# A change to a kernel

A Trainium2 kernel in raw Bass. Each change is traced through the code before it is run; then its result is given, and at the end why.

## The inputs

From the reference program:

~~~python
D_MODEL = 1024
BATCH = 1
SEQ = 512
DEPTH = 2
F32 = jnp.float32
N_BRANCH = 4
ROPE_THETA = 500000.0
NORM_EPS = 1e-6
Q_BLOCK = 128
NEG_INF = -1e30
GDN_HEADS = 4
GDN_DK = 64
GDN_DV = 64
GDN_CONV = 4
GDN_CHUNK = 64
MLA_HEADS = 4
MLA_Q_LORA = 256
MLA_KV_LORA = 128
MLA_NOPE = 64
MLA_ROPE = 32
MLA_DV = 64
RWKV_HEADS = 4
RWKV_DH = 64
RWKV_DECAY_LORA = 64
RWKV_AAA_LORA = 64
RWKV_GATE_LORA = 128
RWKV_GN_EPS = 64e-5
DSA_HEADS = 4
DSA_DH = 64
IDX_HEADS = 8
IDX_DH = 64
IDX_TOPK_MAX = 256
D_FF = 4 * D_MODEL
GDN_QKV = 2 * GDN_HEADS * GDN_DK + GDN_HEADS * GDN_DV
GDN_SPLITS = (GDN_QKV, GDN_HEADS, GDN_HEADS, GDN_HEADS * GDN_DV)
MLA_SPLITS = (MLA_Q_LORA, MLA_KV_LORA, MLA_ROPE)
RWKV_W = RWKV_HEADS * RWKV_DH
RWKV_SPLITS = (RWKV_W, RWKV_W, RWKV_W, RWKV_DECAY_LORA, RWKV_AAA_LORA, RWKV_GATE_LORA)
DSA_W = DSA_HEADS * DSA_DH
DSA_SPLITS = (IDX_HEADS * IDX_DH, IDX_DH, IDX_HEADS, DSA_W, DSA_W, DSA_W)
GATE_SPLITS = (D_MODEL,) * N_BRANCH
~~~

The reference program's inputs, by name, type and shape:

~~~text
x: float32 [1, 512, 1024]
positions: int32 [1, 512]
mix_norm_g: float32 [2, 1024]
w_in: float32 [2, 1024, 7920]
gdn_conv_w: float32 [2, 4, 768]
gdn_a_log: float32 [2, 4]
gdn_dt_bias: float32 [2, 4]
gdn_norm_g: float32 [2, 64]
mla_q_norm_g: float32 [2, 256]
mla_kv_norm_g: float32 [2, 128]
mla_w_uq: float32 [2, 256, 384]
mla_w_ukv: float32 [2, 128, 512]
rwkv_mu: float32 [2, 1024]
rwkv_w0: float32 [2, 256]
rwkv_w_w2: float32 [2, 64, 256]
rwkv_a0: float32 [2, 256]
rwkv_w_a2: float32 [2, 64, 256]
rwkv_w_g2: float32 [2, 128, 256]
rwkv_k_k: float32 [2, 256]
rwkv_k_a: float32 [2, 256]
rwkv_r_k: float32 [2, 4, 64]
rwkv_ln_w: float32 [2, 256]
rwkv_ln_b: float32 [2, 256]
w_out_gdn: float32 [2, 256, 1024]
w_out_mla: float32 [2, 256, 1024]
w_out_rwkv: float32 [2, 256, 1024]
w_out_dsa: float32 [2, 256, 1024]
w_o: float32 [2, 1024, 1024]
mlp_norm_g: float32 [2, 1024]
w_up: float32 [2, 1024, 4096]
w_down: float32 [2, 4096, 1024]
final_norm_g: float32 [1024]
~~~

## The kernel

This version passes the check below. Parts that the changes do not touch are left out, as marked.

~~~python
from contextlib import ExitStack
import numpy as np
import concourse.bass as bass
from concourse import mybir
ALU = mybir.AluOpType
ACT = mybir.ActivationFunctionType
F32 = mybir.dt.float32
F32R = mybir.dt.float32r
I32 = mybir.dt.int32
AX_X = mybir.AxisListType.X
P = 128
T = 512
D = 1024
L = 2
KT = D // P
TT = T // P
C = 64
NC = T // C
H = 4
# ... lines 20 to 29 left out
LEVELS = (2, 4, 8, 16, 32)
GDN0, MLA0, RWK0, DSA0, GATE0 = 0, 1032, 1448, 2472, 3824
SLOT = 10 * P
RING = 3
SPLIT = 2
QUARTERS = 4
def unit_list():
    u = [("rw", i) for i in range(8)] + [("misc", i) for i in range(2)]
# ... lines 38 to 45 stand in the diff
    for q in range(QUARTERS + 1):
        if q < QUARTERS:
            u += [("up", 8 * q + i) for i in range(8)]
        if q >= 1:
            u += [("down", q - 1, i) for i in range(8)]
    return u
UNITS = unit_list()
NU = len(UNITS)
CONST = {}
def _constants():
# ... lines 56 to 67 left out
    parts.append(("first", -1.0 * level(1).T))
    for s in LEVELS:
        parts.append((f"level{s}", level(s)))
    parts.append(("causal", np.where(n[None, :] <= n[:, None], 0.0, NEG)))
# ... lines 72 to 81 left out
    rot_d = rotate(16, 0, C)
    dup = np.zeros((P, P))
# ... lines 84 to 95 left out
    at, cols = 0, []
# ... lines 97 to 101 left out
    return np.ascontiguousarray(np.concatenate(cols, axis=1))
# ... lines 103 to 112 left out
def build(nc, x_in, pos_in, wstream, par_in, const_in, tabs, x_dram, out):
    ctx = ExitStack()
    with ctx:
        def sb(name, shape, dt=F32):
            return ctx.enter_context(nc.sbuf_tensor(name, shape, dt))
        def sem(name):
            return ctx.enter_context(nc.semaphore(name))
        h_hi = sb("h_hi", [P, KT, T], F32R)
        h_lo = sb("h_lo", [P, KT, T], F32R)
        mg = sb("mg", [P, KT, T])
        ring = sb("ring", [P, RING, SLOT])
        w_hi = sb("w_hi", [P, SPLIT, KT, P], F32R)
        w_lo = sb("w_lo", [P, SPLIT, KT, P], F32R)
        consts = sb("consts", [P, NCONST])
        par = sb("par", [P, NPAR])
        yo = sb("yo", [P, 2, 2, T])
        misc = sb("misc", [P, 2, T])
# ... lines 130 to 141 left out
        parts = sb("parts", [P, 4, KT, T], F32R)
        def ar(q, shape, at=0):
            n = int(np.prod(shape))
            v = arena[:, q * T + at:q * T + at + n]
            if len(shape) == 1:
                return v
            names = " ".join("abcd"[:len(shape)])
            return v.rearrange(f"p ({names}) -> p {names}", **{k: s for k, s in zip("abcd", shape)})
        xT = ar(AQ - KT, (KT, T))
        def cst(name):
            a, w = CONST[name]
            return consts[:, a:a + w]
        def pr(name, i=None):
            a, w = PAR[name]
            return par[:, a:a + w] if i is None else par[:, a + i:a + i + 1]
        bank_a = [ctx.enter_context(nc.psum_tensor(f"bank_a{i}", [P, T], F32)) for i in range(4)]
        bank_v = [ctx.enter_context(nc.psum_tensor(f"bank_v{i}", [P, T], F32)) for i in range(4)]
        S, per = {}, {}
        def ev(name, n):
            S[name] = sem(name)
            per[name] = n
# ... lines 163 to 174 stand in the diff
        tab_m_here = sem("tab_m_here")
        out_done = sem("out_done")
        dve_step = sem("dve_step")
        act_step = sem("act_step")
        for name, n in (
            ("split_hi", NU), ("split_lo", NU),
            ("n_sq", 16), ("n_var", 2), ("n_rec", 2), ("n_rs", 2), ("n_g", 16), ("n_hi", 16), ("n_h", 16),
            ("x_t", 0), ("o_tok", 0), ("tab", 0), ("tab_sin", 0), ("tab_arg", 0), ("init", 0),
# ... lines 183 to 186 left out
            ("r_mean", 2), ("r_sq2", 1), ("r_gv", 2), ("r_gr", 1), ("r_gs", 1), ("r_out", 1),
# ... lines 188 to 191 left out
            ("g_wt", 2), ("g_u", TT), ("g_ws", NC), ("g_s", NC), ("g_o", NC),
            ("g_sq2", 1), ("g_gv", 2), ("g_gr", 1), ("g_gs", 1), ("g_out", 1),
            ("misc_in", 2), ("ab_in", 1),
            ("d_in", 8), ("d_vf", 2), ("d_v", 2), ("d_ik", 2), ("d_rot", 8), ("d_sc", 24), ("d_acc", 24), ("d_bias", 4),
            ("d_ss", 16), ("d_p", 16), ("d_pn", 16), ("d_pt", 16), ("d_o", 16), ("d_kz", 2),
            ("m_in", 2), ("m_sq", 1), ("m_nv", 2), ("m_rec", 1), ("m_rs", 1), ("m_c", 1), ("m_q", 4), ("m_k", 4), ("m_v", 2),
# ... lines 198 to 203 left out
        def at(l, name, k):
            return l * per[name] + k
# ... lines 206 to 210 left out
            def next(self, pool, done):
                i = self.used[pool] % 4
                self.used[pool] += 1
                sem_, value = self.reader[pool][i]
                self.counts[done] = self.counts.get(done, 0) + 1
                self.reader[pool][i] = (S[done], self.counts[done])
                return (bank_a if pool == "a" else bank_v)[i], sem_, value
# ... lines 218 to 220 left out
            def next(self):
                self.n += 1
                return self.n
            def bank(self):
                return self.banks[(self.n - 1) % 4]
        def own_half(view, parts, i):
            return view.rearrange("p (f x c) -> p f x c", f=2, x=parts)[:, :, i, :]
        def merges_to(g):
            return sum(UNITS[i % NU][0] == "merge" for i in range(g))
        block = ctx.enter_context(nc.Block())
        R = dict(
            rw=ar(0, (4, T + 1)), rm=ar(9, (8, T)), sw=ar(5, (2, T)), cs=ar(7, (2, T)), a=ar(35, (2, T)), g=ar(29, (2, T)),
            p=ar(17, (2, T)), pi=ar(19, (2, T)), pe=ar(21, (2, T)), kk=ar(23, (2, T)), tmp=ar(25, (2, T)),
            rt=ar(27, (2, T)), et=ar(0, (2, T)), bz=ar(31, (2, 2, T)), kz=ar(35, (2, 2, T)),
            bh=ar(39, (2, T)), kh=ar(41, (2, T)), bon=ar(43, (2, T)),
            e_tok=ar(17, (TT, 256)), v_tok=ar(19, (TT, 256)), b_tok=ar(21, (TT, 256)), k_tokz=ar(23, (TT, 2, 256)),
            u=ar(9, (M, P)), ark=ar(0, (M, P)), arb=ar(4, (M, P)), akk=ar(39, (M, P)),
            x_bd=ar(31, (M, P)), y_bd=ar(35, (M, P)), t_bd=ar(13, (M, P)),
            wt=ar(13, (2, T)), y1=ar(15, (TT, 256)), up=ar(17, (TT, 256)), o=ar(9, (2, T)), sq=ar(11, (2, T)),
        )
        G = dict(
            ci=mg[:, 0:6, :], zi=mg[:, 6:8, :], co=ar(31, (6, T)), z=ar(13, (2, T)), sig=ar(37, (6, T)), sq=ar(0, (4, T)), rs=ar(15, (4, T)),
            egc=ar(15, (2, T)), ers=ar(17, (2, T)), beta=ar(19, (2, T)), kb=ar(0, (2, T)), rt=ar(2, (2, T)), et=ar(4, (2, T)),
            bh=ar(21, (2, T)), vb=ar(23, (2, T)), kz=ar(25, (2, 2, T)), d=ar(7, (M, P)), u=ar(37, (M, P)), arb=ar(41, (M, P)),
            e_tok=ar(15, (TT, 256)), v_tok=ar(19, (TT, 256)), b_tok=ar(17, (TT, 256)),
            x_bd=ar(25, (M, P)), y_bd=ar(29, (M, P)), t_bd=ar(7, (M, P)),
            wt=ar(0, (2, T)), up=ar(4, (TT, 256)), o=ar(7, (2, T)), sq2=ar(9, (2, T)),
            g_wide=ar(41, (M * C,)), b_wide=ar(43, (M * C,)),
        )
        Dv = dict(
            rl=ar(0, (2, T)), sc=ar(2, (T,)), wk=ar(3, (T,)), gt=ar(4, (T,)), eq=ar(5, (T,)), cum=ar(6, (T,)), bias=ar(7, (TT, T)),
            ss=ar(11, (4, T)), iq=ar(15, (4, T)), q=ar(19, (2, T)), k=ar(21, (2, T)), vf=ar(23, (2, T)), pt=ar(23, (2, TT, P)),
# ... lines 253 to 259 stand in the diff
        xin = ar(0, (TT, D))
        xout = ar(0, (TT, D))
        mg_hi, mg_lo = parts[:, 0], parts[:, 1]
        up_hi = [parts[:, 0], parts[:, 2]]
        up_lo = [parts[:, 1], parts[:, 3]]
        relu = ar(32, (2, T))
        relu2 = ar(34, (2, T))
        squares = [ar(8, (KT, T)), ar(16, (KT, T))]
        POS = dict(i=ar(20, (T,)).bitcast(I32), f=ar(21, (T,)), ang=ar(22, (T,)), k=ar(23, (T,)), sin=ar(24, (2, T)), cos=ar(26, (2, T)),
                   red=ar(28, (2, T)))
# ... lines 270 to 284 stand in the diff
                    if l == 0:
                        sp.wait_ge(S["x_t"], 8)
# ... lines 287 to 294 stand in the diff
            sp.dma_start(out.rearrange("(t p) d -> p t d", p=P), xout).then_inc(out_done, 16)
            sp.wait_ge(out_done, 16)
        @block.gpsimd
        def _(pool):
            pool.dma_start(par[:], par_in[0]).then_inc(par_here, 16)
            for g in range(L * NU):
                l, u = divmod(g, NU)
                pool.wait_ge(S["split_hi"], g + 1)
                for half in range(2):
                    ks = slice(4 * half, 4 * half + 4)
                    raw = ring[:, g % RING, 4 * half * P:4 * (half + 1) * P].rearrange("p (k n) -> p k n", n=P)
                    ins = nc.gpsimd.tensor_tensor(w_lo[:, g % SPLIT, ks, :], raw, w_hi[:, g % SPLIT, ks, :].bitcast(F32), ALU.subtract)
                ins.then_inc(S["split_lo"], 1)
                if g == 3:
                    for i in range(2):
# ... lines 310 to 320 stand in the diff
                    pool.wait_ge(S["n_g"], at(l, "n_g", 16))
                    pool.dma_start(par[:], par_in[l + 1]).then_inc(par_here, 16)
        @block.tensor
        def _(pe):
            mm = nc.tensor.matmul
            banks = Banks()
            unit = [0]
            def begin_unit(want, l):
                g = unit[0]
                assert UNITS[g % NU] == want and g // NU == l, (UNITS[g % NU], want)
# ... lines 331 to 333 left out
            def split_product(g, b, hi, lo, sem_name=None, k0=0):
                s = g % SPLIT
                for k in range(KT):
                    if sem_name:
                        pe.wait_ge(S[sem_name], k0 + k + 1)
                    mm(b[:], w_hi[:, s, k, :], hi[:, k, :], start=k == 0, stop=False)
                    mm(b[:], w_hi[:, s, k, :], lo[:, k, :], start=False, stop=False)
                pe.wait_ge(S["split_lo"], g + 1)
                for k in range(KT):
                    ins = mm(b[:], w_lo[:, s, k, :], hi[:, k, :], start=False, stop=k == KT - 1)
                return ins
            def feat_group(want, l, hi, lo, pool, done, sem_name=None, k0=0):
                g = begin_unit(want, l)
                b, reader, emptied = banks.next(pool, done)
                pe.wait_ge(reader, emptied)
                split_product(g, b, hi, lo, sem_name, k0).then_inc(a_full if pool == "a" else v_full, 1)
            def norm_sum(n):
                b, reader, emptied = banks.next("v", "n_var")
                pe.wait_ge(reader, emptied)
                for k in range(KT):
# ... lines 354 to 378 stand in the diff
                        b, reader, emptied = banks.next("a", x + "_tok")
                        pe.wait_ge(reader, emptied)
                        for t2 in range(2):
                            for f in range(2):
                                c = t2 * 256 + f * P
                                t = 2 * half + t2
                                ins = nc.tensor.transpose(b[:, c:c + P], s[:, f, t * P:(t + 1) * P], cst("ident"))
                        ins.then_inc(a_full, 1)
            def pair_matrices(lz, rhs, x):
                for t in range(TT):
                    b, reader, emptied = banks.next("v", x + "_mat")
                    pe.wait_ge(reader, emptied)
                    for h in range(H):
                        ins = mm(b[:, h * P:(h + 1) * P], lz[:, h // 2, h % 2, t * P:(t + 1) * P],
                                 rhs[:, h // 2, t * P:(t + 1) * P], start=True, stop=True)
                    ins.then_inc(v_full, 1)
            def block_products(pool, done, t, lhs, rhs):
                b, reader, emptied = banks.next(pool, done)
                pe.wait_ge(reader, emptied)
                for h in range(H):
                    m = t * H + h
                    ins = mm(b[:, h * P:(h + 1) * P], lhs[:, m, :], rhs(m), start=True, stop=True)
                ins.then_inc(v_full if pool == "v" else a_full, 1)
            def of_pair(src):
                return lambda m: src[:, m // H, (m % H) // 2 * P:((m % H) // 2 + 1) * P]
# ... lines 404 to 440 left out
            def scan(l, x, V, fill):
                pe.wait_ge(S[x + "_s0"], at(l, x + "_s0", 1))
                pe.wait_ge(S[x + "_wt"], at(l, x + "_wt", 2))
                for c in range(NC):
# ... lines 445 to 460 left out
                    cols = [slice(h * C, (h + 1) * C) for h in range(H)]
# ... lines 462 to 475 left out
            def block_sums(l, need, k, src, tiles, done):
                pe.wait_ge(S[need], at(l, need, k))
                for i in range(tiles):
                    b, reader, emptied = banks.next("v", done)
                    pe.wait_ge(reader, emptied)
                    mm(b[:], cst("blocks"), src[:, i, :], start=True, stop=True).then_inc(v_full, 1)
            def attention(l, x, q_of, k_of, v, fill):
                steps = [(qt, h) for qt in range(TT) for h in range(H)]
                for i in range(len(steps) + 3):
                    if i < len(steps):
                        qt, h = steps[i]
                        b, reader, emptied = banks.next("v", x + "_ss")
                        pe.wait_ge(reader, emptied)
                        mm(b[:, 0:(qt + 1) * P], q_of(h, qt), k_of(h, (qt + 1) * P), start=True, stop=True).then_inc(v_full, 1)
                    if 2 <= i < len(steps) + 2:
                        j = i - 2
                        qt, h = steps[j]
                        b, reader, emptied = banks.next("a", x + "_pt")
                        pe.wait_ge(reader, emptied)
                        pe.wait_ge(S[x + "_pn"], at(l, x + "_pn", j + 1))
                        for k in range(qt + 1):
                            ins = nc.tensor.transpose(b[:, k * P:(k + 1) * P], V_ss(x)[:, j % 4, k * P:(k + 1) * P], cst("ident"))
                        ins.then_inc(a_full, 1)
                    if i >= 3:
                        j = i - 3
                        qt, h = steps[j]
                        b, reader, emptied = banks.next("v", x + "_o")
                        pe.wait_ge(reader, emptied)
                        pe.wait_ge(S[x + "_pt"], at(l, x + "_pt", j + 1))
                        rows = slice((h % 2) * C, (h % 2 + 1) * C)
                        for k in range(qt + 1):
                            ins = mm(b[rows, 0:P], v[:, k, h * C:(h + 1) * C], V_pt(x)[:, j % 2, k, :],
                                     start=k == 0, stop=k == qt)
                        ins.then_inc(v_full, 1)
                    fill(i)
            def V_ss(x):
# ... lines 512 to 520 stand in the diff
                    ins = nc.tensor.transpose(b[:, t * P:(t + 1) * P], xin[:, t, k * P:(k + 1) * P], cst("ident"))
                ins.then_inc(v_full, 1)
            for l in range(L):
                norm_sum(2 * l)
                rw = iter(range(8))
                def project_rw(count):
                    for _ in range(count):
                        i = next(rw)
                        if i == 0:
                            feat_group(("rw", i), l, h_hi, h_lo, "a", "r_in", "n_h", at(l, "n_h", 0))
                        else:
                            feat_group(("rw", i), l, h_hi, h_lo, "a", "r_in")
                def low_rank(weights, act_tile):
                    for f in range(2):
                        b, reader, emptied = banks.next("a", "r_lora")
                        pe.wait_ge(reader, emptied)
                        mm(b[:], weights[:, f * P:(f + 1) * P], act_tile, start=True, stop=True).then_inc(a_full, 1)
# ... lines 538 to 551 left out
                for t in range(TT):
                    ins = nc.tensor.transpose(b[:, t * P:(t + 1) * P], misc[:, 1, t * P:(t + 1) * P], cst("ident"))
                ins.then_inc(a_full, 1)
                feat_group(("gd", 0), l, h_hi, h_lo, "a", "g_in")
                block_sums(l, "r_bsq", 2, R["tmp"], 2, "r_bon")
                for i in range(1, 6):
                    feat_group(("gd", i), l, h_hi, h_lo, "a", "g_in")
# ... lines 559 to 569 left out
                through(l, "r", R, R["y1"])
                scan(l, "r", R, lambda c: None)
                feat_group(("gd", 6), l, h_hi, h_lo, "a", "g_z")
                block_sums(l, "r_o", NC, R["o"], 2, "r_mean")
                feat_group(("gd", 7), l, h_hi, h_lo, "a", "g_z")
                block_sums(l, "r_sq2", 1, R["sq"], 2, "r_gv")
                todo = list(range(4))
                def fill_r():
# ... lines 578 to 585 stand in the diff
                        b, reader, emptied = banks.next("a", "g_feat")
                        pe.wait_ge(reader, emptied)
                        for t in range(TT):
                            m = t * H + 2 * f
                            wide = G["g_wide" if src == "g" else "b_wide"][:, m * C:(m + 2) * C]
                            ins = mm(b[:, t * P:(t + 1) * P], wide, cst(rhs), start=True, stop=True)
                        ins.then_inc(a_full, 1)
                b, reader, emptied = banks.next("v", "g_gc")
                pe.wait_ge(reader, emptied)
                mm(b[:, 0:M], cst("upto"), gsm[:, 4, :], start=True, stop=True).then_inc(v_full, 1)
                for t in range(TT):
                    b, reader, emptied = banks.next("v", "g_row")
                    pe.wait_ge(reader, emptied)
                    for h in range(H):
                        ins = mm(b[:, h * P:(h + 1) * P], gsm[:, 4, t * H + h:t * H + h + 1].to_broadcast([P, P]), cst("upto"),
                                 start=True, stop=True)
                    ins.then_inc(v_full, 1)
                fill_r()
                fill_r()
                pe.wait_ge(S["g_prep"], at(l, "g_prep", 2))
                transposes((G["et"], G["vb"], G["bh"]), "g")
                pair_matrices(G["kz"], G["kb"], "g")
                pair_matrices(G["kz"], G["co"][:, 0:2, :], "g")
                invert(l, "g", G, lambda n: fill_r() if n == 1 else None)
                pe.wait_ge(S["g_tok"], at(l, "g_tok", 6))
                through(l, "g", G, G["v_tok"])
                scan(l, "g", G, lambda c: None)
                assert not todo
                for i in range(10):
# ... lines 615 to 620 stand in the diff
                    pe.wait_ge(reader, emptied)
                    for t2 in range(2):
                        for f in range(2):
# ... lines 624 to 639 stand in the diff
                    for h in range(8):
                        b, reader, emptied = banks.next("a", "d_sc")
                        pe.wait_ge(reader, emptied)
# ... lines 643 to 655 stand in the diff
                for k in range(2):
                    ins = mm(b[:], cst("ones"), Mv["sq"][:, k, :], start=k == 0, stop=k == 1)
                ins.then_inc(v_full, 1)
                b, reader, emptied = banks.next("v", "m_nv")
                pe.wait_ge(reader, emptied)
                mm(b[:], cst("ones"), Mv["sq"][:, 2, :], start=True, stop=True).then_inc(v_full, 1)
                merge(l, 3, 0, 1)
                pe.wait_ge(S["m_c"], at(l, "m_c", 1))
                for h in range(H):
                    b, reader, emptied = banks.next("a", "m_q")
                    pe.wait_ge(reader, emptied)
                    for k in range(2):
                        ins = mm(b[0:96, :], pr("uq")[:, k * 384 + h * 96:k * 384 + (h + 1) * 96], Mv["cq"][:, k, :], start=k == 0, stop=k == 1)
                    ins.then_inc(a_full, 1)
                for h in range(H):
                    b, reader, emptied = banks.next("a", "m_k")
                    pe.wait_ge(reader, emptied)
                    mm(b[0:64, :], pr("ukv")[:, h * P:h * P + C], misc[:, 0, :], start=True, stop=True).then_inc(a_full, 1)
                for half in range(2):
                    b, reader, emptied = banks.next("a", "m_v")
                    pe.wait_ge(reader, emptied)
                    for t2 in range(2):
                        t = 2 * half + t2
                        ins = mm(b[:, t2 * 256:(t2 + 1) * 256], misc[:, 0, t * P:(t + 1) * P],
                                 pr("ukv").rearrange("p (h n) -> p h n", n=P)[:, :, C:P], start=True, stop=True)
                    ins.then_inc(a_full, 1)
                b, reader, emptied = banks.next("v", "m_krb")
                pe.wait_ge(reader, emptied)
                mm(b[0:96, :], cst("rot_m")[64:96, 0:96], misc[64:96, 1, :], start=True, stop=True).then_inc(v_full, 1)
                for h in range(H):
                    b, reader, emptied = banks.next("v", "m_rot")
                    pe.wait_ge(reader, emptied)
                    pe.wait_ge(S["m_q"], at(l, "m_q", h + 1))
                    mm(b[0:96, :], cst("rot_m")[0:96, 0:96], Mv["q"][0:96, h, :], start=True, stop=True).then_inc(v_full, 1)
                merge(l, 3, 0, 2)
                merge(l, 3, 0, 3)
                pe.wait_ge(S["m_rot"], at(l, "m_rot", 4))
                pe.wait_ge(S["m_kr"], at(l, "m_kr", 4))
                pe.wait_ge(S["m_k"], at(l, "m_k", 4))
# ... lines 695 to 703 stand in the diff
                    else:
                        feat_group(("wo", i), l, mg_hi, mg_lo, "v", "wo_done")
                norm_sum(2 * l + 1)
                for q in range(QUARTERS + 1):
                    if q < QUARTERS:
                        for i in range(8):
                            if q == 0 and i == 0:
                                feat_group(("up", i), l, h_hi, h_lo, "a", "up_relu", "n_h", at(l, "n_h", 8))
                            else:
                                feat_group(("up", 8 * q + i), l, h_hi, h_lo, "a", "up_relu")
                    if q >= 1:
                        for i in range(8):
                            hi, lo = up_hi[(q - 1) % 2], up_lo[(q - 1) % 2]
                            if i == 0:
                                feat_group(("down", q - 1, i), l, hi, lo, "v", "down_done", "up_done", at(l, "up_done", 8 * (q - 1)))
                            else:
                                feat_group(("down", q - 1, i), l, hi, lo, "v", "down_done")
            norm_sum(2 * L)
            for t in range(TT):
                for half in range(2):
                    b, reader, emptied = banks.next("a", "o_tok")
                    pe.wait_ge(reader, emptied)
                    if t == 0 and half == 0:
# ... lines 727 to 731 left out
        def _(act):
            act_fn = nc.scalar.activation
            filled = Filled(bank_a)
            def invert(l, x, V, fill):
                for t in range(TT):
                    act.wait_ge(a_full, filled.next())
                    b = filled.bank()
                    act_fn(V["t_bd"][:, t * H:(t + 1) * H, :], b[:].rearrange("p (m n) -> p m n", n=P), ACT.Copy).then_inc(S[x + "_ti"], 1)
# ... lines 740 to 754 left out
            def after_inverse(l, x, V):
                for f in range(2):
                    act.wait_ge(a_full, filled.next())
                    b = filled.bank()
                    act_fn(V["wt"][:, f, :], b[:], ACT.Copy).then_inc(S[x + "_wt"], 1)
# ... lines 760 to 765 left out
            def outputs(l, x, V, fill):
                for c in range(NC):
                    act.wait_ge(a_full, filled.next())
                    b = filled.bank()
                    act_fn(V["o"][:, :, c * C:(c + 1) * C], b[:, 0:P].rearrange("p (f n) -> p f n", n=C), ACT.Copy).then_inc(S[x + "_o"], 1)
                    fill(c)
            sigs = [0]
            def merge_sig(l):
                for _ in range(2):
# ... lines 775 to 777 left out
                    if n >= 2:
                        act.wait_ge(S["mg_done"], n - 1)
                    act_fn(sg[:, n % 2, :], b[:], ACT.Sigmoid).then_inc(S["mg_sig"], 1)
# ... lines 781 to 783 left out
            def split_next():
                g = units[0]
                if g < L * NU:
                    act.wait_ge(w_here[g % RING], 16 * (g // RING + 1))
                    act_fn(w_hi[:, g % SPLIT, :, :], ring[:, g % RING, 0:KT * P].rearrange("p (k n) -> p k n", n=P),
                           ACT.Copy).then_inc(S["split_hi"], 1)
                    units[0] += 1
# ... lines 791 to 794 left out
            def norm_root(n, parts=True):
                act.wait_ge(S["n_rec"], n + 1)
                act_fn(sg[:, 0, :], sg[:, 0, :], ACT.Sqrt).then_inc(S["n_rs"], 1)
                if parts:
                    for k in range(KT):
                        act.wait_ge(S["n_g"], n * KT + k + 1)
                        act_fn(h_hi[:, k, :], mg[:, k, :], ACT.Copy).then_inc(S["n_hi"], 1)
            def attention(l, x, V, fill):
                steps = [(qt, h) for qt in range(TT) for h in range(H)]
                for i in range(len(steps) + 3):
                    if i < len(steps):
                        qt, h = steps[i]
# ... lines 807 to 809 left out
                    if 2 <= i < len(steps) + 2:
                        j = i - 2
                        qt, h = steps[j]
# ... lines 813 to 816 left out
                        act_fn(V["pt"][:, j % 2, 0:qt + 1, :], b[:, 0:(qt + 1) * P].rearrange("p (k n) -> p k n", n=P), ACT.Copy).then_inc(S[x + "_pt"], 1)
# ... lines 818 to 820 left out
            for l in range(L):
# ... lines 822 to 829 left out
                def take_rw(i):
# ... lines 831 to 834 left out
                    act_fn(R["rw"][:, i % 4, 1:T + 1], b[:], ACT.Copy).then_inc(S["r_in"], 1)
                    split_next()
                def take_low_rank(name, bias):
                    for f in range(2):
# ... lines 839 to 842 left out
                        else:
                            act_fn(R[name][:, f, :], b[:], ACT.Copy).then_inc(S["r_lora"], 1)
# ... lines 845 to 866 left out
                for i in range(2):
                    act.wait_ge(a_full, filled.next())
                    b = filled.bank()
                    act_fn(misc[:, i, :], b[:], ACT.Copy).then_inc(S["misc_in"], 1)
# ... lines 871 to 873 left out
                act_fn(ab[:, :, :], b[:].rearrange("p (t n) -> p t n", n=P)[:, :, 96:112], ACT.Copy).then_inc(S["ab_in"], 1)
                for i in range(6):
                    act.wait_ge(a_full, filled.next())
                    b = filled.bank()
                    act_fn(G["ci"][:, i, :], b[:], ACT.Copy).then_inc(S["g_in"], 1)
# ... lines 879 to 888 left out
                for i in range(2):
                    act.wait_ge(a_full, filled.next())
                    b = filled.bank()
                    act_fn(G["zi"][:, i, :], b[:], ACT.Copy).then_inc(S["g_z"], 1)
# ... lines 893 to 897 left out
                act_fn(R["sq"], R["sq"], ACT.Sqrt).then_inc(S["r_gs"], 1)
# ... lines 899 to 904 left out
                act_fn(G["rs"], G["rs"], ACT.Sqrt).then_inc(S["g_l2s"], 1)
                merge_sig(l)
                act.wait_ge(S["g_qk"], at(l, "g_qk", 1))
                for i in range(6):
# ... lines 909 to 912 left out
                    act_fn(dst, b[:], ACT.Exp if i < 4 else ACT.Copy).then_inc(S["g_feat"], 1)
# ... lines 914 to 923 left out
                for i in range(8):
# ... lines 925 to 929 left out
                    dst = Dv["iq"][:, i, :] if i < 4 else Dv["q"][:, i - 4, :] if i < 6 else Dv["k"][:, i - 6, :]
                    act_fn(dst, b[:], ACT.Copy).then_inc(S["d_in"], 1)
                    split_next()
                for f in range(2):
                    act.wait_ge(a_full, filled.next())
                    b = filled.bank()
                    act_fn(Dv["vf"][:, f, :], b[:], ACT.Copy).then_inc(S["d_vf"], 1)
                    split_next()
                for half in range(2):
                    act.wait_ge(a_full, filled.next())
                    b = filled.bank()
                    act_fn(Dv["v"][:, 2 * half:2 * half + 2, :], b[:].rearrange("p (t n) -> p t n", n=256), ACT.Copy).then_inc(S["d_v"], 1)
                i = 0
                for qt in range(1, TT):
                    n = (qt + 1) * P
                    for h in range(8):
                        act.wait_ge(a_full, filled.next())
                        b = filled.bank()
                        if i >= 2:
                            act.wait_ge(S["d_acc"], at(l, "d_acc", i - 1))
# ... lines 950 to 963 stand in the diff
                merge_sig(l)
                for h in range(H):
                    act.wait_ge(a_full, filled.next())
                    b = filled.bank()
                    act_fn(Mv["q"][0:96, h, :], b[0:96, :], ACT.Copy).then_inc(S["m_q"], 1)
                for h in range(H):
                    act.wait_ge(a_full, filled.next())
                    b = filled.bank()
                    act_fn(Mv["k"][0:64, h, :], b[0:64, :], ACT.Copy).then_inc(S["m_k"], 1)
                for half in range(2):
                    act.wait_ge(a_full, filled.next())
                    b = filled.bank()
                    act_fn(Mv["v"][:, 2 * half:2 * half + 2, :], b[:].rearrange("p (t n) -> p t n", n=256), ACT.Copy).then_inc(S["m_v"], 1)
                merge_sig(l)
                merge_sig(l)
                attention(l, "m", Mv, lambda i: None)
                mg_tile = 0
                for _ in range(4):
                    merge_sig(l)
                    for m in range(mg_tile, mg_tile + 2):
                        act.wait_ge(S["mg_done"], at(l, "mg_done", 24 + m + 1))
                        act_fn(mg_hi[:, m, :], mg[:, m, :], ACT.Copy).then_inc(S["mg_hi"], 1)
# ... lines 986 to 1011 left out
            for t in range(TT):
                for half in range(2):
                    act.wait_ge(a_full, filled.next())
                    b = filled.bank()
                    act_fn(xout[:, t, half * T:(half + 1) * T], b[:], ACT.Copy).then_inc(S["o_tok"], 1)
        @block.vector
        def _(dve):
# ... lines 1019 to 1035 left out
            def norm(n, gain, parts=True):
                dve.wait_ge(v_full, filled.next())
                b = filled.bank()
                v.tensor_scalar(sg[:, 0, :], b[:], 1.0 / D, EPS, MUL, ADD).then_inc(S["n_var"], 1)
# ... lines 1040 to 1043 left out
                for k in range(KT + 1):
                    if k < KT:
                        v.scalar_tensor_tensor(mg[:, k, :], xT[:, k, :], pr(gain, k), sg[:, 0, :], MUL, MUL).then_inc(S["n_g"], 1)
                    if parts and k >= 1:
                        dve.wait_ge(S["n_hi"], n * KT + k)
                        v.tensor_tensor(h_lo[:, k - 1, :], mg[:, k - 1, :], h_hi[:, k - 1, :].bitcast(F32), SUB).then_inc(S["n_h"], 1)
# ... lines 1050 to 1106 left out
            def merge(l, first=False):
                for _ in range(2):
                    n = merged[0]
                    m = n % 8
                    dve.wait_ge(v_full, filled.next())
                    b = filled.bank()
                    dve.wait_ge(S["mg_sig"], n + 1)
                    s = sg[:, n % 2, :]
                    if first:
                        v.tensor_tensor(mg[:, m, :], b[:], s, MUL).then_inc(S["mg_done"], 1)
                        dve.wait_ge(S["mg_done"], reached("mg_done"))
                    else:
                        tt(s, b[:], s, MUL)
                        v.tensor_tensor(mg[:, m, :], mg[:, m, :], s, ADD).then_inc(S["mg_done"], 1)
                        dve.wait_ge(S["mg_done"], reached("mg_done"))
                    merged[0] += 1
            def attention(l, x, V, scale, bias, slot, fill):
                steps = [(qt, h) for qt in range(TT) for h in range(H)]
                for i in range(len(steps) + 3):
                    if i < len(steps):
                        qt, h = steps[i]
# ... lines 1128 to 1136 left out
                    if 1 <= i <= len(steps):
                        j = i - 1
                        qt, h = steps[j]
# ... lines 1140 to 1145 left out
                    if i >= 3:
                        qt, h = steps[i - 3]
# ... lines 1148 to 1150 left out
                        v.tensor_copy(yo[rows, slot, h // 2, qt * P:(qt + 1) * P], b[rows, 0:P]).then_inc(S[x + "_o"], 1)
# ... lines 1152 to 1161 left out
            for l in range(L):
# ... lines 1163 to 1281 left out
                v.tensor_tensor(R["sq"], R["o"], R["o"], MUL).then_inc(S["r_sq2"], 1)
# ... lines 1283 to 1285 left out
                for f in range(2):
                    dve.wait_ge(v_full, filled.next())
                    b = filled.bank()
                    v.tensor_scalar(R["sq"][:, f, :], b[:], 1.0 / C, GN_EPS, MUL, ADD).then_inc(S["r_gv"], 1)
                    dve.wait_ge(S["r_gv"], reached("r_gv"))
                v.reciprocal(R["sq"], R["sq"]).then_inc(S["r_gr"], 1)
# ... lines 1292 to 1297 left out
                v.tensor_tensor(yo[:, 0, :, :], R["o"], R["g"], MUL).then_inc(S["r_out"], 1)
                dve.wait_ge(S["r_out"], reached("r_out"))
                v.tensor_tensor(G["sq"], G["co"][:, 0:4, :], G["co"][:, 0:4, :], MUL).then_inc(S["g_sq"], 1)
# ... lines 1301 to 1310 left out
                for i, nm in ((4, "g_wide"), (5, "b_wide")):
                    v.tensor_copy(G[nm].rearrange("p (m n) -> p m n", n=C), gsm[:, i, :].unsqueeze(2).to_broadcast([P, M, C])).then_inc(S["g_g"], 1)
# ... lines 1313 to 1315 left out
                for i in range(4):
                    dve.wait_ge(v_full, filled.next())
                    b = filled.bank()
                    v.tensor_scalar(G["rs"][:, i, :], b[:], EPS, None, ADD).then_inc(S["g_l2"], 1)
                    dve.wait_ge(S["g_l2"], reached("g_l2"))
                v.reciprocal(G["rs"], G["rs"]).then_inc(S["g_l2r"], 1)
# ... lines 1322 to 1324 left out
                v.tensor_tensor(G["co"][:, 2:4, :], G["co"][:, 2:4, :], G["rs"][:, 2:4, :], MUL).then_inc(S["g_qk"], 1)
# ... lines 1326 to 1373 left out
                v.tensor_tensor(yo[:, 1, :, :], G["o"], G["z"], MUL).then_inc(S["g_out"], 1)
                dve.wait_ge(S["g_out"], reached("g_out"))
# ... lines 1376 to 1383 left out
                ins.then_inc(S["d_ik"], 1)
                dve.wait_ge(S["d_ik"], reached("d_ik"))
                dve.wait_ge(v_full, filled.next())
                b = filled.bank()
                v.tensor_tensor(Dv["tmp"], b[:], sin, MUL).then_inc(S["d_ik"], 1)
                dve.wait_ge(S["d_ik"], reached("d_ik"))
# ... lines 1390 to 1392 left out
                for i in range(8):
# ... lines 1394 to 1398 left out
                    v.tensor_tensor(x_, x_, Dv["tmp"], ADD).then_inc(S["d_rot"], 1)
                    dve.wait_ge(S["d_rot"], reached("d_rot"))
                for hp in range(2):
                    v.tensor_scalar(Dv["kz"][:, :, hp, :], Dv["k"], hm[hp], None, MUL).then_inc(S["d_kz"], 1)
                    dve.wait_ge(S["d_kz"], reached("d_kz"))
                i = 0
                for qt in range(1, TT):
# ... lines 1406 to 1418 left out
                    src = sc
                    for r in range(TOPK // 8):
                        link(v.max(m8[:], src))
                        if r < TOPK // 8 - 1:
                            link(v.match_replace(wk, m8[:], src, -3e38))
                            src = wk
# ... lines 1425 to 1431 left out
                    v.tensor_scalar(Dv["bias"][:, qt, 0:n], gt, -NEG, NEG, MUL, ADD).then_inc(S["d_bias"], 1)
# ... lines 1433 to 1440 left out
                v.tensor_copy(Mv["bias"][:, 3 * P:T], cst("causal")).then_inc(S["m_bias"], 1)
                dve.wait_ge(S["m_bias"], reached("m_bias"))
                dve.wait_ge(S["m_in"], at(l, "m_in", 2))
                tt(Mv["sq"][:, 0:2, :], Mv["cq"], Mv["cq"], MUL)
                v.tensor_tensor(Mv["sq"][:, 2, :], misc[:, 0, :], misc[:, 0, :], MUL).then_inc(S["m_sq"], 1)
# ... lines 1446 to 1449 left out
                v.tensor_scalar(Mv["rs"][:, 0, :], b[:], 1.0 / 256, EPS, MUL, ADD).then_inc(S["m_nv"], 1)
# ... lines 1451 to 1453 left out
                v.tensor_scalar(Mv["rs"][:, 1, :], b[:], 1.0 / 128, EPS, MUL, ADD).then_inc(S["m_nv"], 1)
                dve.wait_ge(S["m_nv"], reached("m_nv"))
                v.reciprocal(Mv["rs"], Mv["rs"]).then_inc(S["m_rec"], 1)
# ... lines 1457 to 1460 left out
                v.scalar_tensor_tensor(misc[:, 0, :], misc[:, 0, :], pr("kv_g", 0), Mv["rs"][:, 1, :], MUL, MUL).then_inc(S["m_c"], 1)
# ... lines 1462 to 1465 left out
                v.tensor_tensor(Mv["tmp"][rp, :], b[rp, :], sin, MUL).then_inc(S["m_krb"], 1)
                dve.wait_ge(S["m_krb"], reached("m_krb"))
                tt(Mv["kr"][rp, :], misc[rp, 1, :], cos, MUL)
                for h in range(H):
                    v.tensor_tensor(Mv["k"][rp, h, :], Mv["kr"][rp, :], Mv["tmp"][rp, :], ADD).then_inc(S["m_kr"], 1)
                    dve.wait_ge(S["m_kr"], reached("m_kr"))
                for h in range(H):
# ... lines 1473 to 1477 left out
                    v.tensor_tensor(x_, x_, Mv["tmp"][rp, :], ADD).then_inc(S["m_rot"], 1)
# ... lines 1479 to 1513 left out
def stream_layout(w):
# ... lines 1515 to 1518 left out
    for l in range(L):
        wi = w["w_in"][l]
        for u, unit in enumerate(UNITS):
# ... lines 1522 to 1539 left out
            elif kind == "merge":
                br = unit[1]
# ... lines 1542 to 1555 left out
        at, n = PAR[name]
# ... lines 1557 to 1595 left out
~~~

## The check

Each version is built for the chip and then run in the instruction-level simulator with its race detector on. The run must end, and the outputs must be finite and agree with the reference within bounds. A version can fail by a data race, a semaphore race, a deadlock, NaN or inf, wrong values, a read of memory that it has not written, or a refusal by the build. The simulator fills memory that was never written with NaN and refuses most reads of bytes that still belong to an earlier tile. The race detector takes semaphore waits and drains, with what follows from them, as order. Queue order serves between TensorE's matmuls and transposes, except in the row-tile case below; on another engine it does not order a compute instruction's write after an earlier compute instruction's read, whatever the distance. It also counts as data races, when nothing orders them, two engines on one PSUM bank and 32-partition quadrant, reads included; two matmuls from different row tiles of one tiling mode into one bank and quadrant; and two Pool instructions in which different Q7 cores both read or both write the same 16 partitions, the cores being counted from each operand's start partition. A wait on an engine's compute instruction covers its earlier compute instructions. Most reads of SBUF or PSUM bytes last written under another tensor's name are refused, padding included.

## Change 1, to the kernel above

~~~diff
--- before.py
+++ after.py
@@ -38,8 +38,9 @@
     u += [("gd", i) for i in range(8)]
     u += [("merge", 2, i) for i in range(8)]
     u += [("ds", i) for i in range(10)]
-    u += [("merge", 0, i) for i in range(8)]
+    u += [("merge", 0, i) for i in range(4)]
     u += [("cq", i) for i in range(2)]
+    u += [("merge", 0, i) for i in range(4, 8)]
     u += [("merge", 3, i) for i in range(8)]
     u += [("merge", 1, i) for i in range(8)]
     u += [("wo", i) for i in range(8)]
@@ -163,12 +164,11 @@
         a_full = sem("a_full")
         v_full = sem("v_full")
         w_here = [sem(f"w_here{i}") for i in range(RING)]
-        wout_used = sem("wout_used")
         x_away = sem("x_away")
         x_back = sem("x_back")
         const_here = sem("const_here")
         par_here = sem("par_here")
-        x_here = sem("x_here")
+        x_here = [sem(f"x_here{i}") for i in range(2)]
         pos_here = sem("pos_here")
         tab_out = sem("tab_out")
         tab_d_here = sem("tab_d_here")
@@ -253,7 +253,7 @@
             v=ar(25, (TT, 256)), tab=ar(27, (2, T)), ikz=ar(29, (2, T)), kz=ar(31, (2, 2, T)), tmp=ar(35, (T,)),
         )
         Mv = dict(
-            cq=ar(0, (2, T)), sq=ar(2, (3, T)), rs=ar(5, (2, T)), q=ar(7, (4, T)), k=ar(11, (4, T)), v=ar(15, (TT, 256)),
+            cq=ar(37, (2, T)), sq=ar(2, (3, T)), rs=ar(5, (2, T)), q=ar(7, (4, T)), k=ar(11, (4, T)), v=ar(15, (TT, 256)),
             tab=ar(17, (2, T)), tmp=ar(19, (T,)), bias=ar(20, (T,)), kr=ar(21, (T,)),
             ss=ar(22, (4, T)), pt=ar(26, (2, TT, P)),
         )
@@ -270,15 +270,17 @@
         rotors = ("d", "m")
         @block.sync
         def _(sp):
-            sp.dma_start(xin, x_in.rearrange("(t p) d -> p t d", p=P)).then_inc(x_here, 16)
             sp.dma_start(consts[:], const_in).then_inc(const_here, 16)
+            for half in range(2):
+                cols = slice(half * D // 2, (half + 1) * D // 2)
+                sp.dma_start(xin[:, :, cols], x_in.rearrange("(t p) d -> p t d", p=P)[:, :, cols]).then_inc(x_here[half], 16)
             sp.dma_start(POS["i"], pos_in.partition_broadcast(P)).then_inc(pos_here, 16)
             for g in range(L * NU):
                 l, u = divmod(g, NU)
                 if g >= RING:
                     sp.wait_ge(S["split_lo"], g - RING + 1)
                     if UNITS[(g - RING) % NU][0] == "merge":
-                        sp.wait_ge(wout_used, merges_to(g - RING + 1))
+                        sp.wait_ge(S["mg_done"], merges_to(g - RING + 1))
                 kts = 10 if UNITS[u][0] == "merge" else 8
                 sp.dma_start(ring[:, g % RING, 0:kts * P], wstream[g, :, 0:kts * P]).then_inc(w_here[g % RING], 16)
                 if UNITS[u] == ("rw", 4):
@@ -287,8 +289,8 @@
                     else:
                         sp.wait_ge(S["down_done"], at(l - 1, "down_done", 8 * QUARTERS))
                     sp.dma_start(x_dram, xT).then_inc(x_away, 16)
-                if UNITS[u] == ("cq", 0):
-                    sp.wait_ge(S["g_out"], at(l, "g_out", 1))
+                if UNITS[u] == ("merge", 1, 0):
+                    sp.wait_ge(S["m_o"], at(l, "m_o", 1))
                     sp.wait_ge(x_away, 16 * (l + 1))
                     sp.dma_start(xT, x_dram).then_inc(x_back, 16)
             sp.wait_ge(S["o_tok"], 8)
@@ -310,11 +312,11 @@
                         pool.wait_ge(S["tab"], i + 1)
                         pool.dma_start(tabs[i, 0], POS["cos"][:, i, :]).then_inc(tab_out, 16)
                         pool.dma_start(tabs[i, 1], POS["sin"][:, i, :]).then_inc(tab_out, 16)
-                if UNITS[u] == ("ds", 8):
+                if UNITS[u] == ("ds", 0):
                     pool.wait_ge(tab_out, 64)
-                    pool.wait_ge(S["g_out"], at(l, "g_out", 1))
+                    pool.wait_ge(S["g_u"], at(l, "g_u", TT))
                     pool.dma_start(Dv["tab"], tabs[0].rearrange("k p t -> p k t")).then_inc(tab_d_here, 16)
-                if UNITS[u] == ("cq", 1):
+                if UNITS[u] == ("merge", 3, 0):
                     pool.wait_ge(S["d_o"], at(l, "d_o", 16))
                     pool.dma_start(Mv["tab"], tabs[1].rearrange("k p t -> p k t")).then_inc(tab_m_here, 16)
                 if UNITS[u] == ("up", 2) and l + 1 < L:
@@ -354,25 +356,22 @@
                     pe.wait_ge(S["n_sq"], n * KT + k + 1)
                     ins = mm(b[:], cst("ones"), squares[n % 2][:, k, :], start=k == 0, stop=k == KT - 1)
                 ins.then_inc(v_full, 1)
-            def merge(l, br, slot, i):
+            def merge(l, br, slot, i, output=None):
+                raw = []
                 for j in range(2):
                     g = begin_unit(("merge", br, 2 * i + j), l)
+                    raw.append(ring[:, g % RING, :])
+                    b, reader, emptied = banks.next("a", "mg_sig")
+                    pe.wait_ge(reader, emptied)
+                    split_product(g, b, h_hi, h_lo).then_inc(a_full, 1)
+                if output:
+                    pe.wait_ge(S[output], at(l, output, per[output]))
+                for j in range(2):
                     b, reader, emptied = banks.next("v", "mg_done")
                     pe.wait_ge(reader, emptied)
                     for k in range(2):
-                        ins = mm(b[:], ring[:, g % RING, (KT + k) * P:(KT + k + 1) * P], yo[:, slot, k, :], start=k == 0, stop=k == 1)
+                        ins = mm(b[:], raw[j][:, (KT + k) * P:(KT + k + 1) * P], yo[:, slot, k, :], start=k == 0, stop=k == 1)
                     ins.then_inc(v_full, 1)
-                    b, reader, emptied = banks.next("a", "mg_sig")
-                    pe.wait_ge(reader, emptied)
-                    for k in range(KT):
-                        ins = mm(b[:], w_hi[:, g % SPLIT, k, :], h_hi[:, k, :], start=k == 0, stop=False)
-                        if k == 0:
-                            ins.then_inc(wout_used, 1)
-                        mm(b[:], w_hi[:, g % SPLIT, k, :], h_lo[:, k, :], start=False, stop=False)
-                    pe.wait_ge(S["split_lo"], g + 1)
-                    for k in range(KT):
-                        ins = mm(b[:], w_lo[:, g % SPLIT, k, :], h_hi[:, k, :], start=False, stop=k == KT - 1)
-                    ins.then_inc(a_full, 1)
             def transposes(srcs, x):
                 for s in srcs:
                     for half in range(2):
@@ -512,9 +511,9 @@
                 return (Dv if x == "d" else Mv)["ss"]
             def V_pt(x):
                 return (Dv if x == "d" else Mv)["pt"]
-            pe.wait_ge(x_here, 16)
             pe.wait_ge(const_here, 16)
             for k in range(KT):
+                pe.wait_ge(x_here[k // 4], 16)
                 b, reader, emptied = banks.next("v", "x_t")
                 pe.wait_ge(reader, emptied)
                 for t in range(TT):
@@ -578,8 +577,7 @@
                     if todo:
                         merge(l, 2, 0, todo.pop(0))
                 block_sums(l, "g_sq", 1, G["sq"], 4, "g_l2")
-                pe.wait_ge(S["r_out"], at(l, "r_out", 1))
-                fill_r()
+                merge(l, 2, 0, todo.pop(0), "r_out")
                 pe.wait_ge(S["g_g"], at(l, "g_g", 2))
                 for src, rhs in (("g", "upto"), ("g", "after"), ("b", "ident")):
                     for f in range(2):
@@ -615,6 +613,18 @@
                     if i == 1:
                         block_sums(l, "g_sq2", 1, G["sq2"], 2, "g_gv")
                     feat_group(("ds", i), l, h_hi, h_lo, "a", "d_in" if i < 8 else "d_vf")
+                    if i == 1:
+                        for nm in ("dup", "dup_rot"):
+                            b, reader, emptied = banks.next("v", "d_ik")
+                            pe.wait_ge(reader, emptied)
+                            mm(b[:], cst(nm), misc[:, 1, :], start=True, stop=True).then_inc(v_full, 1)
+                    if 2 <= i:
+                        j = i - 2
+                        src = Dv["iq"][:, j, :] if j < 4 else Dv["q"][:, j - 4, :] if j < 6 else Dv["k"][:, j - 6, :]
+                        b, reader, emptied = banks.next("v", "d_rot")
+                        pe.wait_ge(reader, emptied)
+                        pe.wait_ge(S["d_in"], at(l, "d_in", j + 1))
+                        mm(b[:], cst("rot_d"), src, start=True, stop=True).then_inc(v_full, 1)
                 pe.wait_ge(S["d_vf"], at(l, "d_vf", 2))
                 for half in range(2):
                     b, reader, emptied = banks.next("a", "d_v")
@@ -624,16 +634,6 @@
                             t = 2 * half + t2
                             ins = nc.tensor.transpose(b[:, t2 * 256 + f * P:t2 * 256 + (f + 1) * P], Dv["vf"][:, f, t * P:(t + 1) * P], cst("ident"))
                     ins.then_inc(a_full, 1)
-                for nm in ("dup", "dup_rot"):
-                    b, reader, emptied = banks.next("v", "d_ik")
-                    pe.wait_ge(reader, emptied)
-                    mm(b[:], cst(nm), misc[:, 1, :], start=True, stop=True).then_inc(v_full, 1)
-                for i in range(8):
-                    src = Dv["iq"][:, i, :] if i < 4 else Dv["q"][:, i - 4, :] if i < 6 else Dv["k"][:, i - 6, :]
-                    b, reader, emptied = banks.next("v", "d_rot")
-                    pe.wait_ge(reader, emptied)
-                    pe.wait_ge(S["d_in"], at(l, "d_in", i + 1))
-                    mm(b[:], cst("rot_d"), src, start=True, stop=True).then_inc(v_full, 1)
                 pe.wait_ge(S["d_rot"], at(l, "d_rot", 8))
                 pe.wait_ge(S["d_kz"], at(l, "d_kz", 2))
                 for qt in range(1, TT):
@@ -643,13 +643,13 @@
                         mm(b[:, 0:(qt + 1) * P], Dv["iq"][:, h // 2, qt * P:(qt + 1) * P], Dv["ikz"][:, h % 2, 0:(qt + 1) * P],
                            start=True, stop=True).then_inc(a_full, 1)
                     merge(l, 0, 1, qt - 1)
+                    if qt == 2:
+                        for i in range(2):
+                            feat_group(("cq", i), l, h_hi, h_lo, "a", "m_in")
                 merge(l, 0, 1, 3)
                 attention(l, "d", lambda h, qt: Dv["q"][:, h // 2, qt * P:(qt + 1) * P],
                           lambda h, n: Dv["kz"][:, h // 2, h % 2, 0:n], Dv["v"], lambda i: None)
-                pe.wait_ge(S["d_o"], at(l, "d_o", 16))
-                for i in range(2):
-                    feat_group(("cq", i), l, h_hi, h_lo, "a", "m_in")
-                merge(l, 3, 0, 0)
+                merge(l, 3, 0, 0, "d_o")
                 pe.wait_ge(S["m_sq"], at(l, "m_sq", 1))
                 b, reader, emptied = banks.next("v", "m_nv")
                 pe.wait_ge(reader, emptied)
@@ -695,9 +695,8 @@
                 pe.wait_ge(S["m_v"], at(l, "m_v", 2))
                 attention(l, "m", lambda h, qt: Mv["q"][0:96, h, qt * P:(qt + 1) * P],
                           lambda h, n: Mv["k"][0:96, h, 0:n], Mv["v"], lambda i: None)
-                pe.wait_ge(S["m_o"], at(l, "m_o", 16))
                 for i in range(4):
-                    merge(l, 1, 1, i)
+                    merge(l, 1, 1, i, "m_o")
                 for i in range(8):
                     if i == 0:
                         feat_group(("wo", i), l, mg_hi, mg_lo, "v", "wo_done", "mg_lo", at(l, "mg_lo", 0))
@@ -950,14 +949,14 @@
                         act_fn(Dv["rl"][:, i % 2, 0:n], b[:, 0:n], ACT.Relu).then_inc(S["d_sc"], 1)
                         i += 1
                     merge_sig(l)
+                    if qt == 2:
+                        for j in range(2):
+                            act.wait_ge(a_full, filled.next())
+                            b = filled.bank()
+                            act_fn(Mv["cq"][:, j, :], b[:], ACT.Copy).then_inc(S["m_in"], 1)
+                            split_next()
                 merge_sig(l)
                 attention(l, "d", Dv, lambda i: None)
-                act.wait_ge(S["d_o"], at(l, "d_o", 16))
-                for j in range(2):
-                    act.wait_ge(a_full, filled.next())
-                    b = filled.bank()
-                    act_fn(Mv["cq"][:, j, :], b[:], ACT.Copy).then_inc(S["m_in"], 1)
-                    split_next()
                 merge_sig(l)
                 act.wait_ge(S["m_rec"], at(l, "m_rec", 1))
                 act_fn(Mv["rs"], Mv["rs"], ACT.Sqrt).then_inc(S["m_rs"], 1)
~~~

### Trace

1. Hunks in order.
 - `unit_list`: the two `cq` units move between `("merge",0,3)` and `("merge",0,4)`.
 - Semaphores: `wout_used` is removed; `x_here` becomes two semaphores.
 - `Mv["cq"]` moves from arena quarter 0 to quarters 37-38.
 - Sync queue: `consts` goes first and x arrives in two column halves. Ring reuse after a merge unit waits `mg_done`. The `xT` reload moves from `("cq",0)` behind `g_out` to `("merge",1,0)` behind `m_o`.
 - Pool: table loads move to `("ds",0)` behind `g_u` and to `("merge",3,0)` behind `d_o`.
 - TensorE: `merge` issues both gates, then both outputs. `x_here` is waited per k, `r_out`/`d_o`/`m_o` waits go inside `merge`, the `d_ik` and `d_rot` products move into the `ds` loop, and `cq` runs at qt == 2.
 - ScalarE: the `cq` evacuations move to qt == 2.

2. Unit order. TensorE takes merge 0 pairs (0,1) at qt=1 and (2,3) at qt=2, then `cq` 0 and 1, then (4,5) at qt=3 and (6,7) after the loop. The list gives merge 0 units 0-3, cq 0-1, merge 0 units 4-7. `begin_unit` asserts agree, and ScalarE consumes two sigmoids and then `cq` at the same place. Counts match.

3. x halves. Half 0 holds columns 0-511 and half 1 holds 512-1023. The transposes for k=0..3 read columns below 512, with `x_here[0]`. k=4 starts at column 512 with `k // 4` = 1, and k=7 ends at 1023. Each semaphore has one DMA and reaches the full 16, so every read is covered.

4. Does the ring slot of a merge unit get overwritten early? `ring` columns KT*P onward are read by the output matmuls. VectorE increments `mg_done` once per unit after waiting `v_full` for those matmuls, and `merges_to(g - RING + 1)` counts units including g-3. For the pair (g, g+1), loading g+3 needs g finished. Both gates use slots already loaded, so the pairing itself needs no slot beyond RING = 3. No overwrite.

5. VectorE bank order. The v queue is now `g_gv` (2), `d_ik` (2), `d_rot` (8). The VectorE code prints `d_ik`, then eight `d_rot`, after `g_out`. At i=1 the `g_sq2` sums precede the `dup` pair. For i=2 the source is j=0 with `d_in` 1; for i=5, j=3 with 4; for i=9, j=7 with 8. All eight are covered and each source is written before its read. In `merge`, v banks remain in unit order. The sequence holds.

6. Is the `Dv["tab"]` target free at `g_u` = TT? It covers quarters 27-28. `G["kz"]` and `x_bd` cover 25-28 and are read in `pair_matrices`, `invert` and `through` on TensorE. The Trainium skill's TensorE page says matmuls complete in program order. The `g_u` lines are left out, but by name and count they evacuate `through` products. Scan uses `wt` 0-1, `rt` 2-3, `up` 4-5, `o` 7-8, `b_tok` 17-18 and `arb` 41-44. The printed map shows no later user of 27-28 among the `G` views. Pool blocks after it has released `ds` 0, and units before it cover everything up to `g_u`. This closes.

7. `cq` at quarters 37-38. The old occupant `G["u"]` is last read in `invert`, before the scan, whose outputs ScalarE has evacuated before the `ds` copies. The printed `Dv` views end at quarter 35. `xT` spans AQ-KT onward, with AQ left out; `arb` ends at 44, so 37-44 is the plausible span. The reload waits for `m_o` 1, and that output follows every `m_q` product, which are the last reads of `cq`. So the data order is good, but the position of that wait in the sync queue needs its own test.

8. Sync queue at the reload. For unit `("merge",1,0)` the queue issues the ring DMA, then `sp.wait_ge(S["m_o"], at(l, "m_o", 1))`; for l=0 the value is 1. Only afterwards does it load `("merge",1,1)`. Call merge 3,7 unit X. Loads up to X+1 are out and X+2 sits behind the wait.

9. Who needs X+2 before `m_o` reaches 1? `split_next` makes ScalarE execute `act.wait_ge(w_here[g % RING], 16 * (g // RING + 1))`. Its call in `merge_sig` falls in the left-out lines after the sigmoid, yet merge units have no other printed splitter, while the printed `cq` and `d_in` loops call it once per consumed unit. With `SPLIT = 2` slots, consuming unit g frees slot g % 2, the place of g+2. The starting number of splits is also left out; two slots filled at the start is what that pattern serves.

10. Running it by hand. Consuming merge 3,6 (X-1) splits X+1 = merge 1,0, already loaded. Consuming merge 3,7 (X) splits X+2 = merge 1,1. ScalarE then waits on `w_here` for a DMA that the sync queue has not issued. This is inside the last `merge_sig(l)`, directly before `attention(l, "m", ...)`.

11. Can `m_o` reach 1 anyway? VectorE's `m_o` needs `v_full` of an output product; TensorE needs `m_pt` = 1 for it. ScalarE writes `pt` inside its attention, after the blocked wait. So ScalarE waits for sync, sync waits for VectorE, VectorE for TensorE, and TensorE for ScalarE. Before the change the wait was for `g_out`, which asked nothing of units beyond `cq` 0. Were only one unit split ahead, consuming X would split X+1 and the ring would not close; the left-out initial fill decides this.

12. Other blocked queues. Pool at `("merge",3,0)` has already raised `split_lo` for it and waits `d_o` 16, which needs only attention d. ScalarE's j=1 split in the first merge 3 pair needs `mg_done` for j=0. TensorE reaches that output after `d_o`, and VectorE reaches it after its own attention. The `r_out` pair closes the same way, since the printed `r_gs` and `g_l2s` square roots come before `merge_sig`. The `m_o` merges come after the attention, so they add no cycle.

13. Weighing. No data race or wrong count is found in the printed lines. The dependency cycle at the `xT` reload occurs in layer 0 on every schedule if weights are split two units ahead, as the two slots indicate. The expected first failure is a deadlock there; the uncertainty is the left-out initial split count.

Verdict before the run: it deadlocks (chance of passing: 30 in 100).

### Result

The version deadlocked.

~~~text
DeadlockException: Deadlock detected!
simulate(): machine quiescent with 47 timeline(s) still parked — deadlock:
  core 0 I-13830: parked on SemWait { wait: SyncWait { sync_type: semaphore, id: 103, ant_name: Some("w_here1"), wait_mode: sem_ge_imm, wait_value: Some(304), wait_reg: None }, receive_overhead_ns: 8 }
  core 0 I-17187: parked on SemWait { wait: SyncWait { sync_type: semaphore, id: 234, ant_name: Some("m_p"), wait_mode: sem_ge_imm, wait_value: Some(1), wait_reg: None }, receive_overhead_ns: 7 }
[cut]
~~~

## Trying a fix

Step 10 found it: in layer 0, merge 1,1 is unit 55, so `w_here1` waits for 16 * (55 // 3 + 1) = 304. The parked `m_p` wait fits step 11. The reload needs only the last reads of `cq`, which `m_q` 4 covers before attention.

~~~diff
--- before.py
+++ after.py
@@ -291,5 +291,5 @@
                     sp.dma_start(x_dram, xT).then_inc(x_away, 16)
                 if UNITS[u] == ("merge", 1, 0):
-                    sp.wait_ge(S["m_o"], at(l, "m_o", 1))
+                    sp.wait_ge(S["m_q"], at(l, "m_q", 4))
                     sp.wait_ge(x_away, 16 * (l + 1))
                     sp.dma_start(xT, x_dram).then_inc(x_back, 16)
~~~

Unit 54's ring load already waits for `mg_done` of unit 51, whose gate ScalarE evacuates after all four `m_q` copies, so the new wait cannot block unit 55. The fourth `m_q` follows every product that reads `cq`, and VectorE's uses precede `m_c`. The remaining risks are a left-out reader of quarters 37 onward and a race later in the run that the deadlock hid; the printed views show neither. Chance of passing: 84 in 100.

The patched version passed the check.

The run confirms the cure: the parked load no longer stands behind an event that needs it, in either layer. It was not run on a chip. The patch keeps every part of the change and moves one wait to an event reached before the score products of attention `m`. That VectorE's uses of `cq` precede `m_c` rests partly on left-out lines. No run tested the other hunks alone.

## Why change 1 failed

The rule is in the code: the sync queue blocks in order, so a wait there must not depend on a load that stands behind it. The Trainium skill's page on debugging hangs names unsatisfiable semaphore waits as a cause, so a chip would hang too (not run). Before the change, the reload waited for `g_out` at `("cq", 0)`, which needs no later unit.

The trace in hindsight. The forecast was right. Steps 8 to 11 decided it: they named the load behind the wait, unit `("merge", 1, 1)`, and the ring of ScalarE, sync, VectorE and TensorE. Recounted, X is 53 and X+2 is 55. Steps 9 to 11 rested on left-out lines, the `split_next` call in `merge_sig` and the initial number of splits; the values of the two parked waits support two units ahead. Step 6 rested on the left-out `g_u` lines and step 7 on `AQ`. The patched version keeps those table loads, the `x_here` halves and the `cq` placement, so the passing run raises no objection to them.

To carry over. When a wait is added to or moved within a queue that blocks in order, list the work behind it, and check that nothing the awaited event needs, such as the load of a unit that is split ahead, is among it.
